# A change to a kernel

A Trainium2 kernel in raw Bass. Each change is traced through the code before it is run; then its result is given, and at the end why.

## The inputs

From the reference program:

~~~python
D_MODEL = 1024
BATCH = 1
SEQ = 256
DEPTH = 1
DEC_BATCH = 1
DEC_SEQ = 64
PAST_LEN = 512
CHUNK = 64
N_META = 16
H_R = 8
HEAD_R = 64
D_R = H_R * HEAD_R
LORA_W = 64
LORA_A = 64
LORA_G = 128
RWKV_IN = 3 * D_R + LORA_W + LORA_A + LORA_G
RWKV_SPLITS = (D_R, 2 * D_R, 3 * D_R, 3 * D_R + LORA_W, 3 * D_R + LORA_W + LORA_A)
LNX_EPS = 64e-5
H_F = 8
HEAD_F = 64
D_F = H_F * HEAD_F
FOX_IN = 3 * D_F + H_F
Q_BLOCK = 128
D_IN = RWKV_IN + FOX_IN
D_MIX = D_R + D_F
N_KEYS = 128
N_EXPERTS = N_KEYS * N_KEYS
PEER_HEADS = 8
PEER_TOPK = 16
D_KEY = 256
D_KEY_HALF = D_KEY // 2
PEER_BLOCK = 256
ALPHA = (2.0 * DEPTH) ** 0.25
BETA = (8.0 * DEPTH) ** -0.25
LN_EPS = 1e-5
kernel_name = 'rwkv7_fox_peer_streaming_step'
~~~

The reference program's inputs, by name, type and shape:

~~~text
x_prompt: float32 [1, 256, 1024]
x_sample: float32 [1, 64, 1024]
state_rwkv_shift: float32 [1, 1, 1, 1792]
state_rwkv_wkv: float32 [1, 1, 8, 64, 64]
cache_fox_k: float32 [1, 1, 512, 8, 64]
cache_fox_v: float32 [1, 1, 512, 8, 64]
cache_fox_logf: float32 [1, 1, 512, 8]
meta_tokens: float32 [16, 1024]
ln_in_g: float32 [1024]
ln_in_b: float32 [1024]
w_in: float32 [1, 1024, 3336]
rwkv_mix: float32 [1, 1792]
rwkv_w0: float32 [1, 512]
rwkv_w2: float32 [1, 64, 512]
rwkv_a0: float32 [1, 512]
rwkv_a2: float32 [1, 64, 512]
rwkv_g2: float32 [1, 128, 512]
rwkv_k_k: float32 [1, 512]
rwkv_k_a: float32 [1, 512]
rwkv_r_k: float32 [1, 8, 64]
rwkv_lnx_g: float32 [1, 512]
rwkv_lnx_b: float32 [1, 512]
fox_b_f: float32 [1, 8]
fox_norm_g: float32 [1, 512]
w_out: float32 [1, 1024, 1024]
ln1_g: float32 [1, 1024]
ln1_b: float32 [1, 1024]
peer_w_q: float32 [1, 1024, 2048]
peer_keys1: float32 [1, 128, 128]
peer_keys2: float32 [1, 128, 128]
peer_u: float32 [1, 16384, 1024]
peer_v: float32 [1, 16384, 1024]
ln2_g: float32 [1, 1024]
ln2_b: float32 [1, 1024]
~~~

## The kernel

This version passes the check below. Parts that the changes do not touch are left out, as marked.

~~~python
from contextlib import ExitStack
import numpy as np
import concourse.bass as bass
from concourse import mybir
ALU = mybir.AluOpType
ACT = mybir.ActivationFunctionType
AX_X = mybir.AxisListType.X
F32 = mybir.dt.float32
F32R = mybir.dt.float32r
U32 = mybir.dt.uint32
P = 128
D = 1024
KT = D // P
N_META, SEQ, DEC, PAST = 16, 256, 64, 512
TP = N_META + SEQ
T = TP + DEC
TQ = T - N_META
H, HD = 8, 64
NJ = H * HD // P
RW_TILES = 14
CH = 64
PADP = -(-TP // CH) * CH
TC = PADP + DEC
NG = TC // P
QB = 104
NVB = -(-TP // QB)
NQB = SEQ // P
# ... lines 28 to 34 stand in the diff
ALPHA = 2.0 ** 0.25
LN_EPS = 1e-5
LNX_EPS = 64e-5
NEG = -1.0e30
NI = NK
RIT = 4
# ... lines 41 to 54 left out
V_ITEMS, K_ITEMS, Q_ITEMS = 4, NJ, NJ
RW_ORDER = [12, 13, 4, 5, 6, 7, 0, 1, 2, 3, 8, 9, 10, 11]
I_K = V_ITEMS
I_Q = I_K + K_ITEMS
I_RW = I_Q + Q_ITEMS
I_WO = I_RW + RW_TILES
# ... lines 61 to 67 stand in the diff
NU = len(UNITS)
FILL = ["G0", "G1", "F0", "G2", "F1", "G3", "M0", "B0", "B1", "B2", "V0", "M1", "F2", "V1", "F3"]
def taken(f):
    act = FILL[f][0] in "GVF"
    return act, sum((x[0] in "GVF") == act for x in FILL[:f + 1])
def kind_of(f):
    return (FILL[f][0], int(FILL[f][1])) if 0 <= f < len(FILL) else ("", 0)
def hi_count(f):
    when = sorted((g + (1 if x[0] == "F" else 2), x[0] == "V", g) for g, x in enumerate(FILL) if x[0] in "VF")
    return [g for _, _, g in when].index(f) + 1
def chunk_tokens(g):
# ... lines 79 to 81 left out
    return [(a, a - N_META, TP - a), (PADP, TP - N_META, DEC)]
def unit_shape(u):
    kind, a, b = u
    if kind == "s":
        return P, KEYS, [(0, 64)] + [(64 + P * i, P) for i in range(4)]
    keys = N_META + P * b + P
    tiles = [(k0, min(QB, keys - k0)) for k0 in range(0, keys, QB)]
    return P, keys, tiles
def build(nc, xT, cols, wbig, wf, w2a2, g2, keysT, ckT, cv, clf, s0T, uT, vE,
          yT, wkvo, ko, vpo, vso, lfo, sho):
    ctx = ExitStack()
    with ctx:
        BASE, SBUF_END = 16512, 229368
        MAIN = P * T * 4
        TAIL = BASE + MAIN
        def at(name, shape, off, dt=F32):
# ... lines 98 to 117 left out
        tail.pos = h1h_at + 2 * KT * T * 4
# ... lines 119 to 174 left out
        ones8 = m.put("ones8", [H, KEYS])
# ... lines 176 to 182 left out
        hT = m.put("hT", [P, KT, T])
        xm = m.put("xm", [P, RW_TILES, TC])
        shs = m.put("shs", [P, RW_TILES, 2])
        states = m.put("states", [P, 8, NJ, HD])
        oT = m.put("oT", [P, NJ, TQ])
        SD = m.put("SD", [P, T])
        DL = m.put("DL", [P, NJ, TC // CH])
        att_at = m.pos
        lf = m.put("lf", [H, 4, T])
        lfs = m.put("lfs", [H, 2, KEYS])
        qx = m.put("qx", [KX, H, TQ])
        kx = m.put("kx", [KX, H, T])
        ckx = m.put("ckx", [KX, H, PAST])
        vp = m.put("vp", [P, NVB, H * HD])
        vs = m.put("vs", [P, 5, H * HD])
        pr = m.put("pr", [P, 2, KEYS])
# ... lines 199 to 201 left out
        xin = at("xin", [P, KT, T], att_at + 24576)
        SQ0 = at("SQ0", [P, KT, T], att_at + 24576 + KT * T * 4)
# ... lines 204 to 210 left out
        AX = g.put("AX", [P, H, P])
        X12 = g.put("X12", [P, H, P])
        bN = g.put("bN", [P, H, HD])
        kN = g.put("kN", [P, H, HD])
        vN = g.put("vN", [P, H, HD])
# ... lines 216 to 221 left out
        o = Region(att_at + 2 * PH * T * 4, att_end)
        X1 = o.put("X1", [P, KT, TQ])
        SQ1 = o.put("SQ1", [P, KT, TQ])
        assert o.pos <= g.pos - 2 * KT * T * 4
# ... lines 226 to 232 left out
        BH = [m.put("BH0", [P, TC]), m.put("BH1", [P, TC]), at("BH2", [P, TC], w2s_at), at("BH3", [P, TC], ones8_at)]
        hTh = at("hTh", [P, KT, T], h1h_at, F32R)
        hTl = at("hTl", [P, KT, T], h1h_at + KT * T * 4, F32R)
        sq = Region(h1h_at, h1h_at + 2 * KT * T * 4)
# ... lines 237 to 241 left out
        LS = r2.put("LS", [P, NJ, TC])
        PS = ctx.enter_context(nc.psum_tensor("PS", [P, 8, 512], F32))
        s_cols, s_small, s_clf, s_cache, s_out = (sem(x) for x in ("s_cols", "s_small", "s_clf", "s_cache", "s_out"))
# ... lines 245 to 250 left out
        s_mean, s_xc, s_sq, s_var, s_sd, s_ln = (sem(x) for x in ("s_mean", "s_xc", "s_sq", "s_var", "s_sd", "s_ln"))
        s_hhi, s_hlo = sem("s_hhi"), sem("s_hlo")
        s_f, s_fz, s_fe, s_logf, s_negc = (sem(x) for x in ("s_f", "s_fz", "s_fe", "s_logf", "s_negc"))
        s_vev, s_pev, s_xm = sem("s_vev"), sem("s_pev"), sem("s_xm")
# ... lines 255 to 285 left out
        def over(ap2, n):
            return ap2.unsqueeze(1).to_broadcast([ap2.shape[0], n, ap2.shape[1]])
        def along(ap2, n):
            return ap2.unsqueeze(2).to_broadcast([ap2.shape[0], ap2.shape[1], n])
# ... lines 290 to 296 left out
        def _(sp):
            sp.dma_start(colv[:], cols).then_inc(s_cols, 16)
# ... lines 299 to 306 left out
            def load(i):
                if i >= RAWS:
                    sp.wait_ge(s_item, i - RAWS + 1)
                sp.dma_start(raw[i % RAWS][:], wbig[i]).then_inc(s_raw[i % RAWS], 16)
            for i in range(I_RW):
                load(i)
# ... lines 313 to 334 stand in the diff
                load(i)
                if i == I_WO + RAWS - 1:
                    sp.wait_ge(s_stt, 6)
                    sp.dma_start(wkvo[:, 0], states[:, 5, :, :]).then_inc(s_out, 16)
                    sp.dma_start(wkvo[:, 1], states[:, 7, :, :]).then_inc(s_out, 16)
            sp.wait_ge(s_gy, 3)
# ... lines 341 to 365 left out
            for q in range(4):
                sp.wait_ge(s_yf, 2 * q + 2)
                sp.dma_start(yT[:, 2 * q:2 * q + 2, N_META:T], XF[:, 2 * q:2 * q + 2, :]).then_inc(s_out, 16)
            sp.wait_ge(s_out, 16 * (NVB + 1 + 1 + 1 + 1 + 2 + 4))
        @block.gpsimd
        def _(pool):
            n = [0]
            def own(ins):
                n[0] += 1
                ins.then_inc(s_pool, 1)
                pool.wait_ge(s_pool, n[0])
            def select(t, pattern, op, base, cm, fill):
                own(nc.gpsimd.affine_select(out=t, in_=t, pattern=pattern, compare_op=op, fill=fill, base=base,
                                            channel_multiplier=cm))
            nc.gpsimd.memset(ones[:], 1.0 / D).then_inc(s_onesg, 1)
            own(nc.gpsimd.memset(ident[:], 0.0))
            select(ident[:], [[-1, P]], ALU.not_equal, 0, 1, 1.0)
# ... lines 383 to 387 left out
            for c in range(2):
                rows = slice(CH * c, CH * c + CH)
                for e, base in ((0, -1), (1, 0)):
                    select(causal[rows, CH * e:CH * e + CH], [[1, CH]], ALU.is_ge, base, -1, 0.0)
                for l in range(6):
# ... lines 393 to 396 left out
                    select(v, [[-2 * b, CH // (2 * b)], [0, b]], ALU.is_ge, 0, 1, 0.0)
                    select(v, pat, ALU.is_ge, b - 1, -1, 0.0)
            own(nc.gpsimd.memset(eye2[:], 0.0))
            select(eye2[:], [[-1, HD]], ALU.not_equal, 0, 1, 1.0)
            select(eye2[:], [[-1, HD]], ALU.not_equal, -HD, 1, 1.0)
            own(nc.gpsimd.memset(amask[:], 0.0))
            select(amask[:], [[-1, P]], ALU.is_ge, 0, 1, NEG)
# ... lines 404 to 421 stand in the diff
                                        ALU.subtract).then_inc(s_wlo_pool, 1)
            for r in range(RW_TILES):
                if r >= 3:
# ... lines 425 to 431 stand in the diff
            n_nm = 0
            for gi in range(NG):
                for l in range(1, 6):
                    for hf in range(2):
                        if l == 1:
                            pool.wait_ge(s_Aev, 4 * gi + 2 * hf + 1)
                        if n_nm >= 2:
                            pool.wait_ge(s_lx, n_nm - 1)
                        nc.gpsimd.tensor_tensor(Nm[:, hf, :, :], NR[:, hf, :, 0, :], over(lev[:, l, :], NJ),
                                                ALU.mult).then_inc(s_nm, 1)
                        n_nm += 1
            wlo_of(I_WO)
            wlo_of(I_WO + 1)
# ... lines 445 to 452 left out
            select(identb[:], [[-1, P]], ALU.not_equal, 0, 1, 1.0)
# ... lines 454 to 459 left out
            for i in range(I_WQ + 1, N_ITEMS):
                wlo_of(i)
# ... lines 462 to 469 left out
            nc.gpsimd.tensor_tensor(H1s[:], H1h[:].bitcast(F32), H1l[:].bitcast(F32), ALU.add).then_inc(s_h1s, 1)
# ... lines 471 to 473 left out
        def _(act):
            n = [0]
            def own(ins):
                n[0] += 1
                ins.then_inc(s_act, 1)
                act.wait_ge(s_act, n[0])
            def A(out, in_, f, **kw):
                return nc.scalar.activation(out, in_, f, **kw)
            def norm_squares(n, X, S):
                for j, k in enumerate(NORM_ORDER[n]):
# ... lines 484 to 493 left out
            def evacuate(i):
                if i < V_ITEMS:
                    if i == V_ITEMS - 1:
                        act.wait_ge(s_item, V_ITEMS)
                        for b in range(NVB):
                            A(vp[0:QB, b, :], PS[0:QB, 4 + b, :], ACT.Copy).then_inc(s_vev, 1)
                        A(vs[HD:P, 4, :], PS[HD:P, 3 + NVB, :], ACT.Copy).then_inc(s_vev, 1)
# ... lines 501 to 503 left out
                if i < I_RW:
                    dst, j, scale, n_t = (kx, i - I_K, 1.0, T) if i < I_Q else (qx, i - I_Q, HD ** -0.5, TQ)
                    A(dst[0:HD, 2 * j, :], b[0:HD, 0:n_t], ACT.Copy, scale=scale)
                    A(dst[0:HD, 2 * j + 1, :], b[HD:P, 0:n_t], ACT.Copy, scale=scale).then_inc(s_pev, 1)
                    return
                r = i - I_RW
# ... lines 510 to 514 left out
                A(s[:, 1:TP + 1], b[:, 0:TP], ACT.Copy)
                A(s[:, PADP + 1:TC + 1], b[:, TP:T], ACT.Copy).then_inc(s_pev, 1)
            def attention(s):
# ... lines 518 to 525 left out
                if 1 <= s <= NU:
# ... lines 527 to 532 left out
                    full = sum(w == QB for _, w in tiles)
                    parts = [(0, 1, 64), (1, 5, P)] if UNITS[u][0] == "s" else [(0, full, QB)] * (full > 0)
# ... lines 535 to 557 left out
            for j in range(KT):
                act.wait_ge(s_ln, j + 1)
# ... lines 560 to 565 left out
            own(A(lf[:, 1, :], lf[:, 1, :], ACT.Exp, scale=-1.0))
            A(lf[:, 1, :], lf[:, 1, :], ACT.Ln, bias=1.0).then_inc(s_fe, 1)
            def channels(r):
# ... lines 569 to 579 left out
                if 3 <= r < 3 + NJ:
                    j = r - 3
                    act.wait_ge(s_xm, 2 + j + 1)
                    if j == 3:
                        act.wait_ge(s_logf, 2)
                    A(BH[j][:], xm[:, NJ + j, :], ACT.Square, scale=col("k_k", j)).then_inc(s_kksq, 1)
                if r == 4:
                    act.wait_ge(s_ls, 1)
                    A(AR[:, 1, :, :], LS[:], ACT.Exp, scale=CDEC).then_inc(s_d, 1)
                if r == 5:
                    act.wait_ge(s_lprev, 1)
# ... lines 591 to 597 stand in the diff
            for i in range(I_WO):
                if 2 <= i < I_WO - 1:
                    whi_of(i + 1)
                if i >= I_RW:
                    attention(2 * (i - I_RW))
                evacuate(i)
                if i >= I_RW:
                    attention(2 * (i - I_RW) + 1)
                    channels(i - I_RW)
            for s in range(2 * RW_TILES, NU + 2):
# ... lines 608 to 625 left out
                if kind == "G":
                    A(xm[:, NJ + x, :], b[:, 0:TC], ACT.Copy).then_inc(s_fill_act, 1)
                if kind == "V":
                    A(GSD[:].rearrange("p j t -> p (j t)"), b, ACT.Sqrt, bias=LNX_EPS).then_inc(s_fill_act, 1)
                if kind == "F":
                    A(FSQ[:, x, :], b[:, 0:TQ], ACT.Sqrt, bias=1e-6).then_inc(s_fill_act, 1)
# ... lines 632 to 638 stand in the diff
                    src = PS[:, 6 + k % 2, :].rearrange("p (h c) -> p h c", c=HD)
                    A(dst[:, :, 0:HD], src, ACT.Copy).then_inc(s_natev, 1)
                for hf in range(2):
                    act.wait_ge(s_tn, 2 * gi + hf + 1)
                    A(Tn[:, hf].rearrange("p j c -> p (j c)"), PS[:, 4 + hf, 0:NJ * CH], ACT.Copy).then_inc(s_tnev, 1)
                    if hf == 0:
                        act.wait_ge(s_akv, gi + 1)
                        A(AX[:, :, HD:P], PS[:, 6, :].rearrange("p (h c) -> p h c", c=HD), ACT.Copy).then_inc(s_akvev, 1)
# ... lines 647 to 663 left out
            whi_of(I_WO)
            whi_of(I_WO + 1)
# ... lines 666 to 673 left out
            for i in range(I_WO + 2, I_WQ):
                whi_of(i)
            norm_squares(1, X1, SQ1)
            whi_of(I_WQ)
            norm_root(1, SD[:, 0:TQ])
            for j in range(KT):
                act.wait_ge(s_ln, KT + j + 1)
# ... lines 681 to 687 left out
            def query(q):
                act.wait_ge(s_item, I_WQ + q + 1)
                A(QT[:, q, :], PS[:, (I_WQ + q) % 2, 0:TQ], ACT.Copy).then_inc(s_qev, 1)
# ... lines 691 to 694 left out
            for i in range(I_WQ + 1, N_ITEMS):
                whi_of(i)
                q = i - 1 - I_WQ
# ... lines 698 to 709 left out
            act.wait_ge(s_out, 16 * (NVB + 6))
# ... lines 711 to 771 left out
        def _(pe):
# ... lines 773 to 777 left out
            def variance(n, S, c1):
                for j, k in enumerate(NORM_ORDER[n]):
# ... lines 780 to 795 left out
            def forget_logits():
                pe.wait_ge(s_wfl, 1)
                pe.wait_ge(s_hlo, KT)
                for k in range(KT):
                    w = slice(H * k, H * k + H)
                    ins = three(PS[0:H, 2, 0:T], wfh[:, w], wfl[:, w], hTh[:, k, :], hTl[:, k, :], k == 0, k == KT - 1)
                ins.then_inc(s_f, 1)
            def split(i):
                pool_did = sum(x <= i for x in POOL_ITEMS)
                if i in POOL_ITEMS:
# ... lines 806 to 821 left out
            def scores_of(s):
                kind, a, qb = UNITS[s]
                rows, keys, tiles = unit_shape(UNITS[s])
                solo = s == 0 or "s" in (kind, UNITS[s - 1][0])
                if s:
                    pe.wait_ge(s_exp, s if solo else s - 1) if (solo or s >= 2) else None
                if kind == "p":
                    out = PS[0:rows, 2 + s % 2, :]
                    mm(out[:, 0:keys], qx[:, a, P * qb:P * qb + rows], kx[:, a, 0:keys], start=True, stop=False)
# ... lines 831 to 837 stand in the diff
                    mm(PS[o_:o_ + HD, 3, 0:DEC], qx[:, h, SEQ:TQ], kx[:, h, TP:T], start=True, stop=False)
                    ins = mm(PS[o_:o_ + HD, 3, 0:DEC], ident[0:HD, 0:HD], amask[0:HD, 0:HD], start=False, stop=True)
                ins.then_inc(s_sc, 1)
            def transposes_of(u):
                kind = UNITS[u][0]
                rows, _, tiles = unit_shape(UNITS[u])
# ... lines 844 to 849 left out
                for i, (k0, w) in enumerate(tiles):
# ... lines 851 to 853 left out
            def values_of(u):
# ... lines 855 to 863 left out
                for e in range(2 if kind == "s" else 1):
# ... lines 865 to 867 left out
                    for i, (k0, w) in enumerate(tiles):
                        v = (vs if kind == "s" else vp)[0:w, i, HD * h:HD * h + HD]
# ... lines 870 to 879 left out
            V0 = [QB * b for b in range(NVB)]
            assert V0[-1] == T - P
            for i in range(V_ITEMS):
                split(i)
                for kk in range(2):
                    k = 2 * i + kk
                    pe.wait_ge(s_hlo, k + 1)
                    for b, t0 in enumerate(V0):
# ... lines 888 to 913 left out
            for i in range(I_K, I_WO):
                if i - I_K >= 2:
                    pe.wait_ge(s_pev, i - I_K - 1)
                r = i - I_RW
                if i == I_K:
                    hold(7, 2)
                if i == I_K + 1:
                    hold(7, 13)
                if i == I_RW:
                    hold(7, 10)
                if r < 0:
                    t0 = N_META if i >= I_Q else 0
                    item(i, hTh[:, :, t0:T], hTl[:, :, t0:T])
# ... lines 927 to 933 stand in the diff
                else:
                    item(i, hTh, hTl, between=lambda: within(r))
                attention(2 * r + 1)
                channels(r)
            for s in range(2 * RW_TILES, NU + 2):
                attention(s)
# ... lines 940 to 956 left out
                    ins = mm(b, blk[:], GSQ[:].rearrange("p j t -> p (j t)"), start=True, stop=True)
                if kind == "F":
                    pe.wait_ge(s_osq, 1)
                    ins = mm(b[:, 0:TQ], blk[:], FSQ[:, x, :], start=True, stop=True)
                ins.then_inc(s_fill, 1)
            pe.wait_ge(s_oev, NU)
# ... lines 963 to 971 stand in the diff
                        pe.wait_ge(s_fill_act if by_act else s_fill_dve, n)
                    if k >= 2:
                        pe.wait_ge(s_natev, 4 * gi + k - 1)
                    for j in range(NJ):
# ... lines 976 to 981 stand in the diff
                for x in range(2):
                    for h in range(H):
                        j, o_ = head(h)
                        for c in range(2):
                            t = slice(P * gi + CH * c, P * gi + CH * c + CH)
                            src = LS[o_:o_ + HD, j, t] if x else BH[j][o_:o_ + HD, t]
# ... lines 988 to 993 stand in the diff
                        for r in CHUNKS:
                            ins = mm(PS[r, 4 + hf, CH * j:CH * j + CH], TT[r, hf, j, :], eye2[r, :], start=True, stop=True)
                    ins.then_inc(s_tn, 1)
                transpose_start(0)
                hold(5, 8)
                pe.wait_ge(s_Aev, 4 * gi + 4)
                pe.wait_ge(s_natev, 4 * gi + 4)
                for h in range(H):
                    for r in CHUNKS:
                        ins = mm(PS[r, 6, HD * h:HD * h + HD], AK[r, h % 2, h // 2, 0, :], vN[r, h, :], start=True, stop=True)
# ... lines 1004 to 1030 left out
                for hf in range(2):
                    pe.wait_ge(s_up, 10 * gi + 9 + hf)
                    for j in range(NJ):
                        for r in CHUNKS:
                            ins = mm(PS[r, hf, P * j:P * j + P], TT[r, hf, j, :], AX[r, 2 * j + hf, :], start=True, stop=True)
                    ins.then_inc(s_w1, 1)
                pe.wait_ge(s_w1ev, 2 * gi + 2)
                for h in range(H):
                    j, o_ = head(h)
                    for c, r in enumerate(CHUNKS):
                        ins = mm(PS[o_:o_ + HD, 2 + c, CH * j:CH * j + CH], X12[r, h, 0:HD], NR[r, h % 2, j, 1, :], start=True, stop=True)
                ins.then_inc(s_y1, 1)
                for h in range(H):
                    j, o_ = head(h)
                    for c, r in enumerate(CHUNKS):
                        out = PS[o_:o_ + HD, c, HD * j:HD * j + HD]
                        ins = mm(out, X12[r, h, 0:HD], bN[r, h, :], start=True, stop=True)
                ins.then_inc(s_y1, 1)
                for h in range(H):
                    j, o_ = head(h)
                    for c, r in enumerate(CHUNKS):
                        out = PS[o_:o_ + HD, 4 + c, HD * j:HD * j + HD]
                        mm(out, bN[r, h, :], X12[r, h, HD:P], start=True, stop=False)
                        ins = mm(out, kN[r, h, :], vN[r, h, :], start=False, stop=True)
                ins.then_inc(s_z, 1)
                pe.wait_ge(s_y1ev, 2 * gi + 1)
                for h in range(H):
                    j, o_ = head(h)
                    for c, r in enumerate(CHUNKS):
                        out = PS[o_:o_ + HD, 2 + c, CH * j:CH * j + CH]
                        mm(out, X12[r, h, HD:P], NR[r, h % 2, j, 1, :], start=True, stop=False)
                        ins = mm(out, vN[r, h, :], AK[r, h % 2, j, 1, :], start=False, stop=True)
# ... lines 1063 to 1087 left out
            item(I_WO, MXh, MXl, ks=FOX)
            pe.wait_ge(s_gsq, NG)
            mm(PS[:, 7, :], blk[:], GSQ[:].rearrange("p j t -> p (j t)"), start=True, stop=True).then_inc(s_fill, 1)
            item(I_WO + 1, MXh, MXl, ks=FOX)
            hold(2, 24)
            pe.wait_ge(s_mxl, NJ + NG)
            for i in range(I_WO, I_WQ):
                if i - I_WO >= 2:
                    pe.wait_ge(s_wo, i - I_WO - 1)
# ... lines 1097 to 1103 left out
            def scores_of_head(h):
# ... lines 1105 to 1107 left out
                for u, t0 in enumerate((0, P, TQ - P)):
# ... lines 1109 to 1112 left out
            for i in range(I_WQ, N_ITEMS):
                q = i - I_WQ
                if q >= 2:
                    pe.wait_ge(s_qev, q - 1)
                item(i, H1h, H1l, ready=s_h1l if i == I_WQ else None)
# ... lines 1118 to 1150 left out
            for x, src in enumerate((sel[:, 0:3], sel[:, 3:6], best[:])):
                if x == 2:
                    pe.wait_ge(s_routed, 2)
                for tt in range(3):
                    ins = nc.tensor.transpose(PS[:, 4 + x, P * tt:P * tt + P],
                                              src[:, tt].rearrange("p h k -> p (h k)"), identb[:])
# ... lines 1157 to 1195 left out
        def _(dve):
            v = nc.vector
            n = [0]
            def own(ins):
                n[0] += 1
                ins.then_inc(s_dve, 1)
                dve.wait_ge(s_dve, n[0])
# ... lines 1203 to 1208 left out
            def norm_apply(n, X, out, sd, g_, b_, lo=None):
# ... lines 1210 to 1212 left out
                for j in range(KT + 3 if lo else KT + 1):
                    if j < KT:
                        tt(X[:, j, :], X[:, j, :], sd, ALU.mult).then_inc(s_nr, 1)
                    if out is not None and 1 <= j <= KT:
                        dve.wait_ge(s_nr, KT * n + j)
                        v.tensor_scalar(out[:, j - 1, :], X[:, j - 1, :], col(g_, j - 1), col(b_, j - 1), ALU.mult,
                                        ALU.add).then_inc(s_ln, 1)
                    if lo and j >= 3:
                        dst, hi, hi_done, done = lo
                        dve.wait_ge(s_ln, KT * n + j - 2)
                        dve.wait_ge(hi_done, j - 2)
                        tt(dst[:, j - 3, :], out[:, j - 3, :], hi[:, j - 3, :].bitcast(F32), ALU.subtract).then_inc(done, 1)
            def wlo_of(i):
                dve.wait_ge(s_whi, i + 1)
                tt(wlo[i % RAWS][:], raw[i % RAWS][:], whi[i % HIS][:].bitcast(F32), ALU.subtract).then_inc(s_wlo, 1)
            dve.wait_ge(s_cols, 16)
            norm_center(0, xin)
            wlo_of(0)
# ... lines 1231 to 1233 left out
            wlo_of(1)
            dve.wait_ge(s_f, 1)
            own(v.tensor_scalar(lf[:, 0, :], PS[0:H, 2, 0:T], col("b_f", rows=H), None, ALU.add))
            v.scalar_tensor_tensor(lf[:, 1, :], lf[:, 0, :], -1.0, lf[:, 0, :], ALU.mult, ALU.max).then_inc(s_fz, 1)
            wlo_of(2)
            dve.wait_ge(s_fe, 1)
            v.scalar_tensor_tensor(lf[:, 2, :], lf[:, 0, :], 0.0, lf[:, 1, :], ALU.min, ALU.subtract).then_inc(s_logf, 1)
# ... lines 1241 to 1245 left out
            def probabilities(u):
# ... lines 1247 to 1249 left out
                v.tensor_scalar(pr[0:rows, u % 2, 0:keys], pr[0:rows, u % 2, 0:keys], st[0:rows, u % 2, 3:4], None,
                                ALU.mult).then_inc(s_norm, 1)
            r_, k_, v_ = (xm[:, NJ * x:NJ * x + NJ, :] for x in range(3))
            def channels(h):
                if h == 6:
                    dve.wait_ge(s_loev, 8)
                    own(v.memset(AR[:, 0, :, TP:PADP], 0.0))
                    for j in range(NJ):
                        ins = v.tensor_tensor_scan(LS[:, j, :], keep[:], AR[:, 0, j, :], 0.0, ALU.mult, ALU.add)
# ... lines 1259 to 1261 left out
                    tt(AR[:, 0, :, :], LS[:], AR[:, 0, :, :], ALU.subtract).then_inc(s_lprev, 1)
                if h in range(7, 15, 2):
                    j = (h - 7) // 2
                    dve.wait_ge(s_n2, j + 1)
                    v.tensor_scalar(BH[j][:], PS[:, 7, 0:TC], float(HD), 1e-24, ALU.mult, ALU.max).then_inc(s_n2m, 1)
                if h in range(8, 16, 2):
# ... lines 1268 to 1285 stand in the diff
                    own(ins)
                if h == 20:
# ... lines 1288 to 1306 stand in the diff
                    wlo_of(i + 1)
                if i == V_ITEMS - 1:
                    dve.wait_ge(s_logf, 1)
                    dve.wait_ge(s_const, 1)
                    dve.wait_ge(s_clf, 16)
                    own(v.tensor_copy(lfs[:, 0, PAST:KEYS], lf[:, 2, TP:T]))
                    v.tensor_tensor_scan(lf[:, 3, 0:TP], ones8[:, 0:TP], lf[:, 2, 0:TP], 0.0, ALU.mult, ALU.add)
                    v.tensor_tensor_scan(lfs[:, 1, :], ones8[:], lfs[:, 0, :], 0.0, ALU.mult, ALU.add).then_inc(s_logf, 1)
                if i >= I_RW:
                    r = i - I_RW
                    t = RW_ORDER[r]
                    if 2 * r < NU:
                        maxima(2 * r)
# ... lines 1320 to 1325 stand in the diff
                    dve.wait_ge(s_state, r + 1)
                    s = pb[:, r % 3, :]
                    own(tt(xm[:, t, :], s[:, 0:TC], s[:, 1:TC + 1], ALU.subtract))
                    own(v.scalar_tensor_tensor(xm[:, t, :], xm[:, t, :], col("mix", t), s[:, 1:TC + 1], ALU.mult, ALU.add))
                    v.memset(xm[:, t, TP:PADP], 0.0).then_inc(s_xm, 1)
                    if 2 * r + 1 < NU:
# ... lines 1332 to 1337 left out
            dve.wait_ge(s_out, 16 * (NVB + 4))
            def head_norm(x, finish):
                for a, _, w in chunk_tokens(x):
# ... lines 1341 to 1345 left out
                    own(tt(y, y, GSD[:, :, a - P * x:a - P * x + w], ALU.mult))
                    for j in range(NJ):
                        ins = v.tensor_scalar(AR[:, 0, j, t], AR[:, 0, j, t], col("lnx_g", j), col("lnx_b", j), ALU.mult,
                                              ALU.add)
                    own(ins)
                    own(tt(y, y, AA[:, :, t], ALU.add))
                    ins = tt(y, y, xm[:, NJ:2 * NJ, t], ALU.mult)
# ... lines 1353 to 1357 left out
            def fill(f):
# ... lines 1359 to 1362 left out
                if kind == "B":
                    c = slice(512 * x, 512 * x + 512)
                    v.scalar_tensor_tensor(AA[:].rearrange("p j t -> p (j t)")[:, c], b, float(HD),
                                           v_.rearrange("p j t -> p (j t)")[:, c], ALU.mult, ALU.mult).then_inc(s_fill_dve, 1)
# ... lines 1367 to 1372 left out
                if kind == "F":
                    dve.wait_ge(s_fill_act, taken(f)[1])
                    own(v.reciprocal(FSQ[:, x, :], FSQ[:, x, :]))
                    own(tt(oT[:, x, :], oT[:, x, :], FSQ[:, x, :], ALU.mult))
                    v.tensor_scalar(oT[:, x, :], oT[:, x, :], col("fnorm", x), None, ALU.mult).then_inc(s_fn, 1)
# ... lines 1378 to 1390 left out
            for gi in range(NG):
                def masked(hf, x, dst):
                    dve.wait_ge(s_A, 2 * gi + x + 1)
                    tt(dst[:, hf].rearrange("p j x t -> p j (x t)"), PS[:, 2 * hf + x, :].rearrange("p (j c) -> p j c", j=NJ),
                       over(causal[:], NJ), ALU.mult).then_inc(s_Aev, 1)
                if gi:
                    dve.wait_ge(s_ya, gi)
                for hf in range(2):
                    masked(hf, 0, NR)
                    dve.wait_ge(s_Aev, 4 * gi + 2 * hf + 1)
                    own(tt(TT[:, hf], NR[:, hf, :, 0, :], over(lev[:, 0, :], NJ), ALU.mult))
                    tt(TT[:, hf], TT[:, hf], over(eye2[:], NJ), ALU.add).then_inc(s_tt, 1)
                    masked(hf, 1, AK)
                for l in range(1, 6):
                    for hf in range(2):
# ... lines 1406 to 1409 left out
                        if l < 5:
                            tt(Tn[:, hf], Tn[:, hf], PS[:, 2 + hf, 0:NJ * CH].rearrange("p (j c) -> p j c", c=CH), ALU.add)
                        tt(TT[:, hf], TT[:, hf], PS[:, 4 + hf, 0:NJ * CH].rearrange("p (j c) -> p j c", c=CH),
                           ALU.add).then_inc(s_up, 1)
# ... lines 1414 to 1417 left out
                tt(Y1[:].rearrange("p j (c t) -> p j c t", c=2), PS[:, 2:4, 0:NJ * CH].rearrange("p c (j t) -> p j c t", t=CH),
                   AR[:, 1, :, P * gi:P * gi + P].rearrange("p j (c t) -> p j c t", c=2), ALU.add).then_inc(s_y1ev, 1)
                dve.wait_ge(s_y1, 2 * gi + 2)
                for c in range(2):
                    ins = tt(MT[:, c, :, :], PS[:, c, 0:NJ * HD].rearrange("p (j k) -> p j k", k=HD),
                             over(eye2[:], NJ), ALU.add)
                ins.then_inc(s_y1ev, 1)
                dve.wait_ge(s_z, gi + 1)
                for c in range(2):
                    ins = tt(Zs[:, c, :, :], PS[:, 4 + c, 0:NJ * HD].rearrange("p (j v) -> p j v", j=NJ),
                             along(DL[:, :, 2 * gi + c], HD), ALU.mult)
# ... lines 1429 to 1431 left out
                for c in range(2):
# ... lines 1433 to 1435 left out
                    own(tt(states[:, s_to, :, :], PS[:, c, 0:NJ * HD].rearrange("p (j v) -> p j v", j=NJ),
                           along(DL[:, :, cc], HD), ALU.mult))
                    tt(states[:, s_to, :, :], states[:, s_to, :, :], Zs[:, c, :, :], ALU.add).then_inc(s_stt, 1)
                    dve.wait_ge(s_y, cc + 1)
                    y = AR[:, 0, :, CH * cc:CH * cc + CH]
                    tt(y, y, PS[:, 2 + c, 0:NJ * CH].rearrange("p (j t) -> p j t", j=NJ), ALU.add).then_inc(s_yev, 1)
# ... lines 1442 to 1453 left out
            for i in range(I_WO, I_WQ):
                if I_WO + 2 <= i + 1 < I_WQ:
                    wlo_of(i + 1)
                dve.wait_ge(s_item, i + 1)
                v.scalar_tensor_tensor(X1[:, i - I_WO, :], hT[:, i - I_WO, N_META:T], ALPHA, PS[:, i % 2, 0:TQ], ALU.mult,
                                       ALU.add).then_inc(s_wo, 1)
                k = i - I_WO
                if k:
# ... lines 1462 to 1464 left out
                    tt(SD[:, 0:TQ], X1[:, 0, :] if k == 1 else SD[:, 0:TQ], X1[:, k, :], ALU.add).then_inc(s_sum, 1)
            norm_center(1, X1)
            wlo_of(I_WQ)
# ... lines 1468 to 1475 left out
            def decode(h, part, done):
# ... lines 1477 to 1483 left out
                if part == 2:
                    return step(tt(hit[:], iota16[:].unsqueeze(1).unsqueeze(1).to_broadcast([P, 6, 16, 16]),
                                   posf[:].unsqueeze(3).to_broadcast([P, 6, 16, 16]), ALU.is_equal))
                if part == 3:
                    return step(tt(hit[:], hit[:], ixf[:].unsqueeze(2).to_broadcast([P, 6, 16, 16]), ALU.mult))
                return step(v.tensor_reduce(sel[:, :, h, :], hit[:], AX_X, ALU.add))
            def route(h, done):
# ... lines 1491 to 1515 left out
                summed = step(tt(cand[:], top[:, 0:3, :].unsqueeze(3).to_broadcast([P, 3, 16, 16]),
                                 top[:, 3:6, :].unsqueeze(2).to_broadcast([P, 3, 16, 16]), ALU.add))
# ... lines 1518 to 1546 left out
            own(v.tensor_reduce(gsum[:], b3, AX_X, ALU.add))
            own(v.reciprocal(gsum[:], gsum[:]))
            tt(b3, b3, along(gsum[:], 16), ALU.mult).then_inc(s_routed, 1)
            def one_hots(i, slot, xs):
                for x in xs:
# ... lines 1552 to 1554 left out
                    ins = v.tensor_scalar(oh[:, o_, 1, :], iotak[:], pair2[:, t], pairg[:, t], ALU.is_equal, ALU.mult)
                if x == 3:
                    ins.then_inc(s_oh, 1)
            def weigh(i, slot, gelus):
# ... lines 1559 to 1562 left out
                tt(w, PS[:, 4 + slot % 4, :].rearrange("p (t e) -> p e t", e=NI), w, ALU.mult).then_inc(s_w, 1)
            def gelu_row(r, slot, groups):
# ... lines 1565 to 1567 left out
                tt(w, PS[:, slot % 4, 0:TQ], w, ALU.mult).then_inc(s_gm, 1)
# ... lines 1569 to 1583 left out
            for x, dst in enumerate((pair1, pair2, pairg)):
                dve.wait_ge(s_pt, x + 1)
                v.tensor_copy(dst[:, 0:2 * P], PS[:, 4 + x, 0:2 * P]).then_inc(s_pairs, 1)
                v.tensor_copy(dst[:, 2 * P:TQ], PS[:, 4 + x, 2 * P + 3 * P - TQ:3 * P]).then_inc(s_pairs, 1)
# ... lines 1588 to 1603 left out
            def down_v(e, b, s, dst, src):
                dve.wait_ge(s_vhi, e * 2 + (b + 1))
                tt(dst[:], src[:], hhv[2 * s + b][:].bitcast(F32), ALU.subtract).then_inc(s_vlo, 1)
# ... lines 1607 to 1625 left out
            for j, k in enumerate(NORM_ORDER[2]):
                if j % NJ == 0:
                    dve.wait_ge(s_down, 2 * NI - 1 + j // NJ)
                v.scalar_tensor_tensor(XF[:, k, :], H1s[:, k, :], ALPHA, PS[:, k, 0:TQ], ALU.mult, ALU.add).then_inc(s_xf, 1)
# ... lines 1630 to 1632 left out
def kernel(**inputs):
# ... lines 1634 to 1637 left out
    RW = RW_TILES * P
# ... lines 1639 to 1655 left out
    cols = np.concatenate([vectors[n].reshape(-1, P).T for n in COLS], axis=1)
    ins = {
        "xT": x.reshape(T, KT, P).transpose(2, 1, 0),
# ... lines 1659 to 1663 left out
        "keysT": np.stack([a["peer_keys1"][0].T, a["peer_keys2"][0].T], axis=1),
        "ckT": a["cache_fox_k"][0, 0].transpose(2, 1, 0),
        "cv": a["cache_fox_v"][0, 0].reshape(PAST, DR),
        "clf": a["cache_fox_logf"][0, 0].T,
# ... lines 1668 to 1671 left out
    outs = {"yT": (P, KT, T), "wkvo": (P, 2, NJ, HD), "ko": (HD, H, T), "vpo": (TP, DR), "vso": (DEC, DR),
            "lfo": (H, T), "sho": (P, RW_TILES, 2)}
# ... lines 1674 to 1683 left out
    y = o["yT"].transpose(2, 1, 0).reshape(T, D)
    sh = o["sho"].transpose(2, 1, 0).reshape(2, RW)
    wkv = o["wkvo"].reshape(2, HD, 2, NJ, HD).transpose(2, 3, 0, 4, 1).reshape(2, H, HD, HD)
    k = o["ko"].transpose(2, 1, 0)
    lf = o["lfo"].T
    one = (1, 1)
    return (y[N_META:TP].reshape(1, SEQ, D), y[TP:].reshape(1, DEC, D),
            sh[0].reshape(*one, 1, RW), wkv[0].reshape(*one, H, HD, HD), k[:TP].reshape(*one, TP, H, HD),
            o["vpo"].reshape(*one, TP, H, HD), lf[:TP].reshape(*one, TP, H),
            sh[1].reshape(*one, 1, RW), wkv[1].reshape(*one, H, HD, HD), k[TP:].reshape(*one, DEC, H, HD),
            o["vso"].reshape(*one, DEC, H, HD), lf[TP:].reshape(*one, DEC, H))
~~~

## The check

Each version is built for the chip and then run in the instruction-level simulator with its race detector on. The run must end, and the outputs must be finite and agree with the reference within bounds. A version can fail by a data race, a semaphore race, a deadlock, NaN or inf, wrong values, a read of memory that it has not written, or a refusal by the build. The simulator fills memory that was never written with NaN and refuses most reads of bytes that still belong to an earlier tile.

## Change 1, to the kernel above

~~~diff
--- before.py
+++ after.py
@@ -28,7 +28,7 @@
 KEYS = PAST + DEC
 MEAN_BANK, VAR_BANK = 2, 3
 NORM_ORDER = [list(range(KT)), list(range(KT)), [2, 3, 0, 1, 4, 5, 6, 7]]
-KX = HD + H
+KX = HD + 1
 NK = 128
 XQ = 4
 PH = 8
@@ -61,7 +61,7 @@
 I_WQ = I_WO + KT
 N_ITEMS = I_WQ + 2 * PH
 RAWS, HIS = 3, 2
-POOL_ITEMS = [*range(I_RW + 1, I_WO + 2), *range(I_WQ + 1, N_ITEMS)]
+POOL_ITEMS = [*range(I_RW + 1, I_RW + 10), I_WO, I_WO + 1, *range(I_WQ + 1, N_ITEMS)]
 PROMPT_UNITS = [("p", h, b) for h in range(H) for b in range(NQB)]
 UNITS = (PROMPT_UNITS[:10] + [("s", 0, 0), ("s", 1, 0)] + PROMPT_UNITS[10:13] + [("s", 2, 0), ("s", 3, 0)]
          + PROMPT_UNITS[13:])
@@ -313,22 +313,38 @@
                 if i == RAWS - 1:
                     sp.wait_ge(s_ln, KT)
                     sp.dma_start(lfs[:, 0, 0:PAST], clf).then_inc(s_clf, 16)
-            sp.wait_ge(s_vev, 4)
-            for b in range(NVB):
-                n = min(QB, TP - QB * b)
-                sp.dma_start(vpo[QB * b:QB * b + n, :], vp[0:n, b, :]).then_inc(s_out, 16)
-            sp.dma_start(vso, vs[HD:P, 4, :]).then_inc(s_out, 16)
-            sp.wait_ge(s_pev, K_ITEMS)
-            sp.dma_start(ko, kx[0:HD, :, :]).then_inc(s_out, 16)
-            sp.wait_ge(s_logf, 1)
-            sp.dma_start(lfo, lf[:, 2, :]).then_inc(s_out, 16)
+                if i == I_K + 3:
+                    sp.wait_ge(s_logf, 2)
+                    for h in range(H):
+                        sp.dma_start(kx[HD:KX, h, 0:TP], lf[h:h + 1, 3, 0:TP]).then_inc(s_negc, 16)
+                        sp.dma_start(kx[HD:KX, h, TP:T], lfs[h:h + 1, 1, PAST:KEYS]).then_inc(s_negc, 16)
+                        sp.dma_start(ckx[HD:KX, h, :], lfs[h:h + 1, 1, 0:PAST]).then_inc(s_negc, 16)
+            def store(x):
+                if x < NVB:
+                    n = min(QB, TP - QB * x)
+                    sp.dma_start(vpo[QB * x:QB * x + n, :], vp[0:n, x, :]).then_inc(s_out, 16)
+                if x == NVB:
+                    sp.dma_start(vso, vs[HD:P, 4, :]).then_inc(s_out, 16)
+                if x == NVB + 1:
+                    sp.wait_ge(s_pev, K_ITEMS)
+                    sp.dma_start(ko, kx[0:HD, :, :]).then_inc(s_out, 16)
+                if x == NVB + 2:
+                    sp.wait_ge(s_logf, 1)
+                    sp.dma_start(lfo, lf[:, 2, :]).then_inc(s_out, 16)
             for i in range(I_RW, I_WO):
                 load(i)
-                if i == I_RW + 3:
-                    sp.dma_start(ckx[0:HD, :, :], ckT).then_inc(s_cache, 16)
+                if i == I_RW:
+                    sp.dma_start(ckx[0:HD, 0:H // 2, :], ckT[:, 0:H // 2, :]).then_inc(s_cache, 16)
+                if i == I_RW + 1:
+                    sp.dma_start(ckx[0:HD, H // 2:H, :], ckT[:, H // 2:H, :]).then_inc(s_cache, 16)
+                if i == I_RW + 2:
                     sp.dma_start(vs[0:HD, 0, :], cv[0:HD, :]).then_inc(s_cache, 16)
                     sp.dma_start(vs[:, 1:4, :], cv[HD:PAST - HD, :].rearrange("(i p) c -> p i c", p=P)).then_inc(s_cache, 16)
+                if i == I_RW + 3:
                     sp.dma_start(vs[0:HD, 4, :], cv[PAST - HD:PAST, :]).then_inc(s_cache, 16)
+                    sp.wait_ge(s_vev, 4)
+                if 4 <= i - I_RW < NVB + 7:
+                    store(i - I_RW - 4)
             sp.wait_ge(s_shift, RW_TILES)
             sp.dma_start(sho, shs[:]).then_inc(s_out, 16)
             for i in range(I_WO, N_ITEMS):
@@ -404,18 +420,12 @@
             own(nc.gpsimd.memset(keep[:], 1.0))
             own(nc.gpsimd.memset(keep[:, 0:TC:CH], 0.0))
             own(nc.gpsimd.memset(ones8[:], 1.0))
-            own(nc.gpsimd.memset(qx[HD:KX, :, :], 0.0))
-            select(qx[HD:KX, :, :], [[-1, H], [0, TQ]], ALU.not_equal, 0, 1, 1.0)
+            own(nc.gpsimd.memset(qx[HD:KX, :, :], -1.0))
             own(nc.gpsimd.memset(pb[:, :, 0:1], 0.0))
             own(nc.gpsimd.memset(pb[:, :, TP + 1:PADP], 0.0))
             own(nc.gpsimd.memset(states[:, 0, :, :], 0.0))
             nc.gpsimd.sem_inc(s_const, 1)
-            pool.wait_ge(s_logf, 2)
-            pool.wait_ge(s_ln, KT)
-            for dst, src in ((kx[HD:KX, :, 0:TP], lf[:, 3, 0:TP]), (kx[HD:KX, :, TP:T], lfs[:, 1, PAST:KEYS]),
-                             (ckx[HD:KX, :, :], lfs[:, 1, 0:PAST])):
-                nc.gpsimd.tensor_scalar(dst, over(src, H), -1.0, 0.0, ALU.mult, ALU.add).then_inc(s_negc, 1)
-            pool.wait_ge(s_negc, 3)
+            pool.wait_ge(s_cols, 16)
             def wlo_of(i):
                 pool.wait_ge(s_whi, i + 1)
                 nc.gpsimd.tensor_tensor(wlo[i % RAWS][:], raw[i % RAWS][:], whi[i % HIS][:].bitcast(F32),
@@ -425,7 +435,7 @@
                     pool.wait_ge(s_xm, r - 2)
                     pool.wait_ge(s_shift, r - 2)
                 nc.gpsimd.tensor_copy(pb[:, r % 3, PADP:PADP + 1], col("shift", RW_ORDER[r])).then_inc(s_state, 1)
-                if r + 1 < RW_TILES:
+                if I_RW + r + 1 in POOL_ITEMS and r + 1 < RW_TILES:
                     wlo_of(I_RW + r + 1)
                 pool.wait_ge(s_pev, I_RW + r - I_K + 1)
                 nc.gpsimd.tensor_copy(shs[:, RW_ORDER[r], :], pb[:, r % 3, TP:TC + 1:TC - TP]).then_inc(s_shift, 1)
@@ -591,7 +601,7 @@
                     A(AR[:, 0, :, :], AR[:, 0, :, :], ACT.Exp, scale=CDEC).then_inc(s_dprev, 1)
                 if r == 6:
                     A(LS[:], LS[:], ACT.Exp, scale=-CDEC).then_inc(s_dprev, 1)
-                if r == 8:
+                if r == 7:
                     act.wait_ge(s_rn, NJ)
                     for j in range(NJ):
                         A(BH[j][:], BH[j][:], ACT.Sqrt).then_inc(s_kkrt, 1)
@@ -632,7 +642,7 @@
             act.wait_ge(s_oev, NU)
             act.wait_ge(s_out, 16 * (NVB + 4))
             for gi in range(NG):
-                for k, dst in enumerate((vN, bN, kN, AX)):
+                for k, dst in enumerate((AX, bN, kN, vN)):
                     act.wait_ge(s_nat, 4 * gi + k + 1)
                     if k == 0 and gi:
                         act.wait_ge(s_ya, gi)
@@ -831,7 +841,7 @@
                     mm(out[:, N_META + P * qb:keys], ident[0:rows, 0:rows], amask[0:rows, 0:rows], start=False,
                        stop=True).then_inc(s_sc, 1)
                     return
-                pe.wait_ge(s_cache, 64)
+                pe.wait_ge(s_cache, 80)
                 for e in range(2):
                     h, o_ = 2 * a + e, HD * e
                     mm(PS[o_:o_ + HD, 2, :], qx[:, h, SEQ:TQ], ckx[:, h, :], start=True, stop=True)
@@ -927,7 +937,7 @@
                     continue
                 if r == 0:
                     item(i, hTh, hTl)
-                    pe.wait_ge(s_negc, 3)
+                    pe.wait_ge(s_negc, 48 * H)
                     pe.wait_ge(s_vev, 4)
                     pe.wait_ge(s_pev, K_ITEMS + Q_ITEMS)
                     attention(0)
@@ -963,9 +973,10 @@
             hold(5, 30)
             for gi in range(NG):
                 tok = slice(P * gi, P * gi + P)
-                for k, src in enumerate(("v", "b", "k", "a")):
+                def natural(k, src):
                     if k == 0:
                         pe.wait_ge(s_prep, 1)
+                    if k == 3:
                         pe.wait_ge(s_xm, RW_TILES)
                     if k < 2 and gi:
                         by_act, n = taken(5 * gi - 2 + (5 * gi + k) % 2)
@@ -976,6 +987,8 @@
                         t = {"v": xm[:, 8 + j, tok], "b": BH[j][:, tok], "k": LS[:, j, tok], "a": AR[:, 0, j, tok]}[src]
                         ins = nc.tensor.transpose(PS[:, 6 + k % 2, P * j:P * j + P], t, ident[:])
                     ins.then_inc(s_nat, 1)
+                for k, src in enumerate("abk"):
+                    natural(k, src)
                 if gi:
                     pe.wait_ge(s_stt, 2 * gi)
                     pe.wait_ge(s_yev, 2 * gi)
@@ -988,6 +1001,7 @@
                             out = PS[CH * c:CH * c + CH, 2 * (h % 2) + x, 2 * CH * j:2 * CH * j + 2 * CH]
                             ins = mm(out.rearrange("p (x t) -> p x t", x=2), src, AR[o_:o_ + HD, :, j, t], start=True, stop=True)
                     ins.then_inc(s_A, 1)
+                natural(3, "v")
                 def transpose_start(hf):
                     pe.wait_ge(s_tt, 2 * gi + hf + 1)
                     for j in range(NJ):
@@ -1268,18 +1282,18 @@
                     j = (h - 8) // 2
                     dve.wait_ge(s_n2m, j + 1)
                     v.reciprocal(BH[j][:], BH[j][:]).then_inc(s_rn, 1)
-                if h == 16:
+                if h == 13:
                     for j in range(NJ):
                         ins = v.tensor_scalar(v_[:, j, :], AA[:, j, :], 1.0, col("k_a", j), ALU.subtract, ALU.mult)
                     own(ins)
-                if h == 17:
+                if h == 15:
                     dve.wait_ge(s_kkrt, NJ)
                     for j in range(NJ):
                         ins = v.scalar_tensor_tensor(BH[j][:], k_[:, j, :], col("k_k", j), BH[j][:], ALU.mult, ALU.mult)
                     own(ins)
-                if h == 18:
+                if h == 16:
                     own(v.scalar_tensor_tensor(k_, v_, 1.0, k_, ALU.add, ALU.mult))
-                if h == 19:
+                if h == 17:
                     dve.wait_ge(s_dprev, 2)
                     for j in range(NJ):
                         ins = v.scalar_tensor_tensor(AR[:, 0, j, :], BH[j][:], -1.0, AR[:, 0, j, :], ALU.mult, ALU.mult)
@@ -1288,19 +1302,19 @@
                     dve.wait_ge(s_d, 1)
                     own(v.tensor_copy(DL[:], AR[:, 1, :, CH - 1:TC:CH]))
                     own(tt(AR[:, 1, :, :], AR[:, 1, :, :], r_, ALU.mult))
-                if h == 21:
+                if h == 18:
                     for j in range(NJ):
                         ins = tt(BH[j][:], BH[j][:], AA[:, j, :], ALU.mult)
                     own(ins)
-                if h == 22:
+                if h == 19:
                     for j in range(NJ):
                         ins = tt(BH[j][:], BH[j][:], LS[:, j, :], ALU.mult)
                     own(ins)
-                if h == 23:
+                if h == 21:
                     for j in range(NJ):
                         ins = v.scalar_tensor_tensor(r_[:, j, :], r_[:, j, :], col("r_k", j), k_[:, j, :], ALU.mult, ALU.mult)
                     own(ins)
-                if h == 24:
+                if h == 22:
                     tt(LS[:], k_, LS[:], ALU.mult).then_inc(s_prep, 1)
             for i in range(I_WO):
                 if 2 <= i < I_RW:
@@ -1320,6 +1334,8 @@
                     if 2 * r < NU:
                         probabilities(2 * r)
                     channels(2 * r - 1)
+                    if i + 1 < I_WO and i + 1 > I_RW and i + 1 not in POOL_ITEMS:
+                        wlo_of(i + 1)
                     if 2 * r + 1 < NU:
                         maxima(2 * r + 1)
                     dve.wait_ge(s_pev, i - I_K + 1)
~~~

### Trace

1. Hunks in order.
 - `KX` 72→65: partition extent of qx, kx, ckx.
 - `POOL_ITEMS`: I_RW=12, I_WO=26, so 13..21, 26, 27, then I_WQ+1 on.
 - SP: 24 DMAs into row 64 of kx/ckx on s_negc; stores spread through `store(x)`; cache loads split into five.
 - Pool: one memset of qx row 64; negc writes and the s_logf, s_ln and s_negc waits gone; s_cols wait added; conditional `wlo_of`.
 - ACT: Sqrt of BH at r=7; natural-copy order AX, bN, kN, vN.
 - PE: s_cache 80; s_negc 384; natural order a, b, k, then v after the s_A matmuls.
 - DVE: `channels` steps moved to h=13, 15, 16, 17, 18, 19, 21, 22; `wlo_of(i+1)` for items outside the pool list.

2. Arithmetic of the bias row. The old code put -c in eight rows and a one-hot in qx. The new code puts +c of head h into `kx[HD:KX, h, ...]` and -1.0 into qx row 64. Both contract to -c of the head. Row 64 of kx is filled over 0:272 and 272:336, all of T; ckx over 0:512. No unwritten element enters the K=65 contraction. The memset starts at partition 64 on Pool, in SBUF: legal. Each DMA is one partition to one partition with equal lengths (272, 64, 512).

3. Are the DMA sources ready? SP at i=7 does `sp.wait_ge(s_logf, 2)`; the second increment is on the lfs scan, behind the lf scan in DVE's strict FIFO. `lfs[:, 0, 0:PAST]` reached that scan through s_clf. Closed.

4. Do the destinations still hold xin or SQ0? From att_at: lf 5376 bytes, lfs to 9984, qx to 20224, kx to 30976, ckx to 47360. xin covers 24576..35328 and SQ0 35328..46080, so kx and ckx overlap them. The removed Pool code had `pool.wait_ge(s_ln, KT)`. SP already executed `sp.wait_ge(s_ln, KT)` at i=2, before i=7. Normalisation of the last tile follows the sums and variance made from those buffers. The earlier cache loads are behind the same wait; vs lies at 53504..63744, clear of SQ0. Closed.

5. Can SP block for ever at i=7? s_logf 2 comes at DVE i=3, after `wlo_of(4)`, which needs raw 4 and `whi_of(4)` (ACT i=3). Loads 0..7 are already issued. `s_const` is signalled without any wait on SP. No cycle.

6. Did PE rely on Pool's s_negc to order the qx memset, ident and amask? Now s_negc comes from DMAs. The chain is memset under `own`, `sem_inc(s_const, 1)`, `dve.wait_ge(s_const, 1)`, s_logf 2, SP, DMA completion, `pe.wait_ge(s_negc, 48 * H)`. 24 DMAs × 16 = 384 = 48×8, so the wait is met only by all of them. The Trainium skill's DMA page warns that partial counts of a shared semaphore prove nothing; this one is the full total. Closed.

7. What else did Pool's removed waits cover? Its next access is `col("shift", ...)`, covered by the new `pool.wait_ge(s_cols, 16)`. pb was memset by Pool itself; shs is below att_at; `wlo_of` waits s_whi. Closed.

8. Stores. NVB=3, so `4 <= i - I_RW < 10` calls store 0..5: three vpo, vso, ko, lfo, six DMAs. With sho, s_out reaches 16×7 = 16×(NVB+4), what ACT and DVE await. s_vev 4 is awaited at I_RW+3, before store(0). Cache: 1+1+2+1 = 5 DMAs = 80. The first "s" unit is s=10, at r=5; the last cache DMA is issued after load(15), which needs item 12. Closed.

9. Weight-residual ownership. Pool does r=0..8, items 13..21. DVE does 0..12 and, at i=21..24, 22..25. For item 22, 23 items minus 9 pool ones is 14, and DVE's 14th is item 22. For item 28, 29-11 = 18: 13+4+1. The body of `split` past its first count is left out; a count formed that way agrees, and no item is missed or done twice.

10. Does the DVE wait on s_whi close a cycle? At i=21, `wlo_of(22)` needs `whi_of(22)`, first in ACT's i=21. ACT's i=20 needs units up to 17, whose maxima DVE did at i=20. DVE's `probabilities(18)` precedes the wlo but needs ACT's attention(18), which follows `whi_of(22)`. PE item 21 uses Pool's residual. At i=24 ACT reaches `whi_of(25)` after evacuating item 23, whose residual DVE made at i=22. No cycle.

11. Sqrt at r=7: `act.wait_ge(s_rn, NJ)` now follows attention(15). The fourth reciprocal is h=14. The printed `channels(2 * r - 1)` gives odd h; the even call is left out, and lies about the end of r=7. DVE there needs evacuate(19) and exp(15), both ahead of channels(7) on ACT. DVE's own `dve.wait_ge(s_kkrt, NJ)` is at h=15, r=8, after h=14. No cycle.

12. Order of `channels`. h=13 writes v_, tiles 8..11; real v tiles arrive at r=10..13 (RW_ORDER positions 10..13), while the temporary is last read at h=16, r=8. AA readiness rests on `dve.wait_ge(s_loev, 8)` at h=6 as before; its writer is left out. h=15 reads k_ before h=16 changes it. h=17 uses BH before h=18 multiplies it by AA; h=19 multiplies by LS before h=22 overwrites LS. h=20 reads r_ before h=21 changes it, and the r tiles end at r=9. h=17 waits s_dprev 2, covering LS too. Each moved multi-instruction step ends in `own`, and the engine is FIFO. Dataflow preserved.

13. Natural copies. Banks: a→6, b→7, k→6 after natev 4gi+1, v→7 after natev 4gi+2. ACT's destination list matches. Does the first write, now AX, hit gi-1 readers? `act.wait_ge(s_ya, gi)` stands at k=0 and guards all four. vN's first reader is after `pe.wait_ge(s_natev, 4 * gi + 4)`. Bank 6 is rewritten after that same wait.

14. s_xm moved to k=3. Do the s_A matmuls into banks 0..3 overtake ACT's evacuation of items 24 and 25? natural(2) waits natev 1, which ACT issues after those evacuations; ACT is strict FIFO. Operands a, b, k and both AR halves are complete at s_prep. v keeps `pe.wait_ge(s_xm, RW_TILES)`. Could AX, bN or kN lie over pb, which DVE still reads until s_xm? The placement of pb is left out, so this stays a small unseen risk.

15. v's transposes now follow the waits on s_stt and s_yev 2gi. These come from DVE's finished gi-1 work, which needs no natev of gi; ACT merely waits for s_nat 4gi+4. No deadlock.

16. Weighing: no printed fault found. The riskiest new access is the DMA write to row 64 of kx and ckx over xin and SQ0, closed by `sp.wait_ge(s_ln, KT)` at i=2. Remaining doubt lies in left-out placements and any unseen s_negc or s_natev user. The forecast is a pass.

Verdict before the run: it passes the check (chance of passing: 84 in 100).

### Result

The version passed the check.

## Why change 1 passed

A near version was refused by the build:

~~~text
ValueError: I-206: neuron-cc cannot compile the DMA traced at kernel.py:318. Its source access pattern on lf_125 is [[1, 1], [1344, 8], [1, 272]] ([step, count] in elements, after Bass reshaped it to match the other side), starting at element 1008. Dim 0 has a step of 1, but dim 0 on SB visits partitions, which are 1344 elements apart in this tensor. To stay inside one partition, make that partition dim 0 with a count of 1 and put the steps in later dims, for example tile[p : p + 1, :].rearrange("o (a b) -> o a b", b=...). To visit several partitions, step a multiple of 1344 elements, or issue one DMA for each step of dim 0.
[cut]
~~~

From that version to this one (the hunks that bear on the fault; 12 others are left out):

~~~diff
--- before.py
+++ after.py
@@ -316,23 +316,34 @@
                 if i == I_K + 3:
                     sp.wait_ge(s_logf, 2)
-                    sp.dma_start(kx[HD:KX, :, 0:TP], lf[:, 3, 0:TP].unsqueeze(0)).then_inc(s_negc, 16)
-                    sp.dma_start(kx[HD:KX, :, TP:T], lfs[:, 1, PAST:KEYS].unsqueeze(0)).then_inc(s_negc, 16)
-                    sp.dma_start(ckx[HD:KX, :, :], lfs[:, 1, 0:PAST].unsqueeze(0)).then_inc(s_negc, 16)
-            sp.wait_ge(s_vev, 4)
-            for b in range(NVB):
-                n = min(QB, TP - QB * b)
-                sp.dma_start(vpo[QB * b:QB * b + n, :], vp[0:n, b, :]).then_inc(s_out, 16)
-            sp.dma_start(vso, vs[HD:P, 4, :]).then_inc(s_out, 16)
-            sp.wait_ge(s_pev, K_ITEMS)
-            sp.dma_start(ko, kx[0:HD, :, :]).then_inc(s_out, 16)
-            sp.wait_ge(s_logf, 1)
-            sp.dma_start(lfo, lf[:, 2, :]).then_inc(s_out, 16)
+                    for h in range(H):
+                        sp.dma_start(kx[HD:KX, h, 0:TP], lf[h:h + 1, 3, 0:TP]).then_inc(s_negc, 16)
+                        sp.dma_start(kx[HD:KX, h, TP:T], lfs[h:h + 1, 1, PAST:KEYS]).then_inc(s_negc, 16)
+                        sp.dma_start(ckx[HD:KX, h, :], lfs[h:h + 1, 1, 0:PAST]).then_inc(s_negc, 16)
+            def store(x):
+                if x < NVB:
+                    n = min(QB, TP - QB * x)
+                    sp.dma_start(vpo[QB * x:QB * x + n, :], vp[0:n, x, :]).then_inc(s_out, 16)
+                if x == NVB:
+                    sp.dma_start(vso, vs[HD:P, 4, :]).then_inc(s_out, 16)
+                if x == NVB + 1:
+                    sp.wait_ge(s_pev, K_ITEMS)
+                    sp.dma_start(ko, kx[0:HD, :, :]).then_inc(s_out, 16)
+                if x == NVB + 2:
+                    sp.wait_ge(s_logf, 1)
+                    sp.dma_start(lfo, lf[:, 2, :]).then_inc(s_out, 16)
             for i in range(I_RW, I_WO):
                 load(i)
-                if i == I_RW + 3:
-                    sp.dma_start(ckx[0:HD, :, :], ckT).then_inc(s_cache, 16)
+                if i == I_RW:
+                    sp.dma_start(ckx[0:HD, 0:H // 2, :], ckT[:, 0:H // 2, :]).then_inc(s_cache, 16)
+                if i == I_RW + 1:
+                    sp.dma_start(ckx[0:HD, H // 2:H, :], ckT[:, H // 2:H, :]).then_inc(s_cache, 16)
+                if i == I_RW + 2:
                     sp.dma_start(vs[0:HD, 0, :], cv[0:HD, :]).then_inc(s_cache, 16)
                     sp.dma_start(vs[:, 1:4, :], cv[HD:PAST - HD, :].rearrange("(i p) c -> p i c", p=P)).then_inc(s_cache, 16)
+                if i == I_RW + 3:
                     sp.dma_start(vs[0:HD, 4, :], cv[PAST - HD:PAST, :]).then_inc(s_cache, 16)
+                    sp.wait_ge(s_vev, 4)
+                if 4 <= i - I_RW < NVB + 7:
+                    store(i - I_RW - 4)
             sp.wait_ge(s_shift, RW_TILES)
             sp.dma_start(sho, shs[:]).then_inc(s_out, 16)
@@ -926,5 +938,5 @@
                 if r == 0:
                     item(i, hTh, hTl)
-                    pe.wait_ge(s_negc, 48)
+                    pe.wait_ge(s_negc, 48 * H)
                     pe.wait_ge(s_vev, 4)
                     pe.wait_ge(s_pev, K_ITEMS + Q_ITEMS)
~~~

The easiest place to break was the move of the forget bias, held as eight partitions of `lf` and `lfs`, into the single partition 64 of `kx` and `ckx`. The near version used one DMA per region, such as `lf[:, 3, 0:TP].unsqueeze(0)`. The message gives that source as [[1, 1], [1344, 8], [1, 272]], starting at 1008. Recounted, 1344 = 4·336 is one row of `lf`, 1008 = 3·336 and 272 = `TP`, so the step over heads crosses partitions in a later dim. The message states the rule: dim 0 visits partitions. The Trainium skill's DMA page agrees and adds that such a source mis-addresses.

This version loops `for h in range(H)` and reads `lf[h:h + 1, 3, 0:TP]`, which is one partition in dim 0, written to one partition of `kx`. The two `lfs` copies had the same form and were changed alike; the message names only `lf`, so their refusal is not run.

The count had to follow: 24 DMAs give 384, and PE waits `pe.wait_ge(s_negc, 48 * H)`. A wait for 48 could pass on partial counts (not run).

The DMA writes over `xin` and `SQ0` stay ordered by `sp.wait_ge(s_ln, KT)`.

On a chip. No chip run of this version is shown, and a pass in the simulator leaves that open.

The trace in hindsight. The forecast was right. Step 2 decided it with "Each DMA is one partition to one partition with equal lengths (272, 64, 512)", and step 6 recounted 384 for the wait. Step 16 ranked the write over `xin` and `SQ0` as riskiest, while the near version broke on the source pattern. The recounted figures hold: `kx` to 30976, `ckx` to 47360, seven `s_out` DMAs, 80 for `s_cache`, item 22 as the fourteenth on DVE. Step 9 leaned on the left-out body of `split`, step 11 on the left-out even `channels` call, step 12 on the left-out AA writer, and step 14 on the unseen place of `pb`. The pass settles these, and unseen `s_negc` users, for the simulated run.

To carry over. When a DMA gathers several SBUF partitions into one, check that each side steps partitions only in dim 0. If it is split into one DMA per partition, recount the semaphore wait to the full total.
